# A change to a kernel

A Trainium2 kernel in Tile. Each change is traced through the code before it is run; then its result is given, and at the end why.

## The reference

~~~python
import jax, jax.numpy as jnp
from jax import lax
import numpy as np
D_MODEL = 1024
BATCH = 1
SEQ = 1024
DEPTH = 1
GRID_W = 64
HEAD_DIM = 64
D_MIX = D_MODEL
A_HEADS = 8
A_KV_HEADS = 2
B_HEADS = 8
A_WIDTH = A_HEADS * HEAD_DIM
A_KV_WIDTH = A_KV_HEADS * HEAD_DIM
B_WIDTH = B_HEADS * HEAD_DIM
SPLITS = (A_WIDTH, A_KV_WIDTH, A_KV_WIDTH, A_WIDTH, B_WIDTH, B_WIDTH, B_WIDTH, B_WIDTH)
D_IN = sum(SPLITS)
Q_BLOCK = 128
AXIS_DIM = HEAD_DIM // 2
ROPE_PAIRS = AXIS_DIM // 2
ROPE_THETA = 10000.0
NA_KH = 8
NA_KW = 16
NA_COL_BLOCK = 16
NA_BAND = NA_COL_BLOCK + NA_KW
EPS = 1e-6
kernel_name = "hymba_gqa_axialrope_natten_encoder"
def _rmsnorm(x, gain):
    x32 = x.astype(jnp.float32)
    y = x32 * lax.rsqrt(jnp.mean(x32 * x32, axis=-1, keepdims=True) + EPS)
    return (y * gain.astype(jnp.float32)).astype(x.dtype)
def _axial_rope_tables(seq, dtype):
    t = jnp.arange(seq, dtype=jnp.int32)
    row = (t // GRID_W).astype(jnp.float32)
    col = (t % GRID_W).astype(jnp.float32)
    inv = ROPE_THETA ** (-jnp.arange(ROPE_PAIRS, dtype=jnp.float32) * (2.0 / AXIS_DIM))
    ang_r = row[:, None] * inv[None, :]
    ang_c = col[:, None] * inv[None, :]
    ang = jnp.concatenate([ang_r, ang_r, ang_c, ang_c], axis=-1)
    return jnp.cos(ang)[:, None, :].astype(dtype), jnp.sin(ang)[:, None, :].astype(dtype)
def _rotate_half_axial(x):
    shp = x.shape
    xr = x.reshape(shp[:-1] + (2, 2, ROPE_PAIRS))
    x1 = xr[..., 0, :]
    x2 = xr[..., 1, :]
    return jnp.stack([-x2, x1], axis=-2).reshape(shp)
def _gqa_blocked(q, k, v):
    b, s, h, d = q.shape
    hk = k.shape[2]
    g = h // hk
    nb = s // Q_BLOCK
    qb = q.reshape(b, nb, Q_BLOCK, hk, g, d).transpose(1, 0, 2, 3, 4, 5)
    scale = d ** -0.5
    def block(qi):
        sc = jnp.einsum('bqkgd,bskd->bkgqs', qi, k).astype(jnp.float32) * scale
        p = jax.nn.softmax(sc, axis=-1).astype(v.dtype)
        return jnp.einsum('bkgqs,bskd->bqkgd', p, v)
    o = lax.map(block, qb)
    return o.transpose(1, 0, 2, 3, 4, 5).reshape(b, s, h * d)
def _neighbourhood_attn(q, k, v, rpb):
    b, s, h, d = q.shape
    rows = s // GRID_W
    kh = min(NA_KH, rows)
    n_cb = GRID_W // NA_COL_BLOCK
    qg = q.reshape(b, rows, GRID_W, h, d)
    kg = k.reshape(b, rows, GRID_W, h, d)
    vg = v.reshape(b, rows, GRID_W, h, d)
    c = np.arange(GRID_W)
    col_start = np.clip(c - NA_KW // 2, 0, GRID_W - NA_KW)
    band_start = np.clip(np.arange(n_cb) * NA_COL_BLOCK - NA_KW // 2, 0, GRID_W - NA_BAND)
    band_cols = band_start[:, None] + np.arange(NA_BAND)[None, :]
    qc = c.reshape(n_cb, NA_COL_BLOCK)
    qcs = col_start.reshape(n_cb, NA_COL_BLOCK)
    kc = band_cols[:, None, :]
    col_valid = (kc >= qcs[..., None]) & (kc < qcs[..., None] + NA_KW)
    col_idx = np.clip(kc - qc[..., None] + (NA_KW - 1), 0, 2 * NA_KW - 2)
    rpb_col = rpb[:, :, col_idx]
    mask = jnp.asarray(col_valid[:, :, None, :])
    scale = d ** -0.5
    def row_block(args):
        r, q_row = args
        r0 = jnp.clip(r - kh // 2, 0, rows - kh)
        k_rows = lax.dynamic_slice_in_dim(kg, r0, kh, axis=1)
        v_rows = lax.dynamic_slice_in_dim(vg, r0, kh, axis=1)
        k_band = jnp.take(k_rows, band_cols, axis=2)
        v_band = jnp.take(v_rows, band_cols, axis=2)
        qb = q_row.reshape(b, n_cb, NA_COL_BLOCK, h, d)
        sc = jnp.einsum('bjqhd,bkjchd->bhjqkc', qb, k_band).astype(jnp.float32) * scale
        row_idx = r0 + jnp.arange(kh) - r + (NA_KH - 1)
        bias = rpb_col[:, row_idx].transpose(0, 2, 3, 1, 4)
        sc = jnp.where(mask, sc + bias.astype(jnp.float32), -jnp.inf)
        p = jax.nn.softmax(sc, axis=(-2, -1)).astype(v.dtype)
        o = jnp.einsum('bhjqkc,bkjchd->bjqhd', p, v_band)
        return o.reshape(b, GRID_W, h * d)
    o = lax.map(row_block, (jnp.arange(rows), qg.transpose(1, 0, 2, 3, 4)))
    return o.transpose(1, 0, 2, 3).reshape(b, s, h * d)
def setup_inputs(seed: int = 0) -> dict:
    key = jax.random.key(seed)
    ks = jax.random.split(key, 9)
    x = jax.random.normal(ks[0], (BATCH, SEQ, D_MODEL), jnp.float32)
    norm_gain = 1.0 + 0.02 * jax.random.normal(ks[1], (DEPTH, D_MODEL), jnp.float32)
    w_in = jax.random.normal(ks[2], (DEPTH, D_MODEL, D_IN), jnp.float32) * D_MODEL ** -0.5
    q_norm_a = 1.0 + 0.02 * jax.random.normal(ks[3], (DEPTH, HEAD_DIM), jnp.float32)
    k_norm_a = 1.0 + 0.02 * jax.random.normal(ks[4], (DEPTH, HEAD_DIM), jnp.float32)
    na_rpb = 0.02 * jax.random.normal(ks[5], (DEPTH, B_HEADS, 2 * NA_KH - 1, 2 * NA_KW - 1), jnp.float32)
    w_out = jax.random.normal(ks[6], (DEPTH, D_MIX, D_MODEL), jnp.float32) * D_MIX ** -0.5
    final_norm_gain = 1.0 + 0.02 * jax.random.normal(ks[7], (D_MODEL,), jnp.float32)
    return {"x": x, "norm_gain": norm_gain, "w_in": w_in, "q_norm_a": q_norm_a,
            "k_norm_a": k_norm_a, "na_rpb": na_rpb, "w_out": w_out,
            "final_norm_gain": final_norm_gain}
def reference(x, norm_gain, w_in, q_norm_a, k_norm_a, na_rpb, w_out, final_norm_gain):
    b, s, _ = x.shape
    cos, sin = _axial_rope_tables(s, x.dtype)
    split_at = [int(v) for v in np.cumsum(SPLITS)[:-1]]
    for l in range(DEPTH):
        h = _rmsnorm(x, norm_gain[l])
        proj = h @ w_in[l]
        q_a, k_a, v_a, g_a, q_b, k_b, v_b, g_b = jnp.split(proj, split_at, axis=-1)
        q_a = _rmsnorm(q_a.reshape(b, s, A_HEADS, HEAD_DIM), q_norm_a[l])
        k_a = _rmsnorm(k_a.reshape(b, s, A_KV_HEADS, HEAD_DIM), k_norm_a[l])
        q_a = q_a * cos + _rotate_half_axial(q_a) * sin
        k_a = k_a * cos + _rotate_half_axial(k_a) * sin
        v_a = v_a.reshape(b, s, A_KV_HEADS, HEAD_DIM)
        o_a = _gqa_blocked(q_a, k_a, v_a) * jax.nn.silu(g_a)
        o_b = _neighbourhood_attn(q_b.reshape(b, s, B_HEADS, HEAD_DIM),
                                  k_b.reshape(b, s, B_HEADS, HEAD_DIM),
                                  v_b.reshape(b, s, B_HEADS, HEAD_DIM), na_rpb[l])
        o_b = o_b * jax.nn.silu(g_b)
        mixed = jnp.concatenate([o_a, o_b], axis=-1)
        x = x + mixed @ w_out[l]
    return _rmsnorm(x, final_norm_gain)
_drawn_inputs = setup_inputs
def setup_inputs(seed=0):
    import zlib
    import numpy as np
    out = dict(_drawn_inputs(seed))
    spreads = {}
    factors = {'norm_gain': 8.0,
     'q_norm_a': 8.0,
     'k_norm_a': 8.0,
     'na_rpb': 34.614,
     'final_norm_gain': 8.194}
    for name, (base, spread) in spreads.items():
        noise = np.random.default_rng([zlib.crc32(name.encode()), seed]).standard_normal(out[name].shape)
        drawn = base * np.exp(spread * noise) if base else spread * noise
        out[name] = __import__('jax').numpy.asarray(drawn.astype(out[name].dtype))
    for name, factor in factors.items():
        out[name] = (out[name] * factor).astype(out[name].dtype)
    return out
~~~

## The kernel

This version passes the check below. Parts that the changes do not touch are left out, as marked.

~~~python
from contextlib import ExitStack
import numpy as np
import concourse.bass as bass
import concourse.tile as tile
from concourse import mybir
from concourse._compat import with_exitstack
F32 = mybir.dt.float32
F16 = mybir.dt.float16
BF16 = mybir.dt.bfloat16
AF = mybir.ActivationFunctionType
OP = mybir.AluOpType
AX = mybir.AxisListType
PSUM = bass.MemoryType.PSUM
P = 128
KC = 8
NU = 8
GC = 256
NH = 8
D = 64
NX = 4
SKEW_A, SKEW_B = 4, 5
FILL_A = [(4, 4.2), (7, 3.4)]
FILL_A_END = 3
FILL_B = [(12, 3.4), (24, 3), (2, 2.5)]
FILL_B_END = 3
SPLIT_AT = (26, 27, 29, 31, 39, 55, 56)
PREP = {2: 4, 3: 0, 4: 2, 12: 0, 13: 0}
NEG = -1.0e38
EPS = 1e-6
LN_P = 14.0 * float(np.log(2.0))
AREA = 34816
SLOTS = {"both": (16384, 2048, 4), "qc": (24576, 2048, 2), "stg1": (28672, 2048, 3), "stg": (16384, 2048, 4),
         "t": (0, 1536, 5), "ptb": (7680, 1536, 5), "ob": (15360, 1024, 1), "th": (22528, 10240, 2), "y": (22528, 2048, 1),
         "p32": (AREA + 14336, 1536, 2)}
BIAS = {(0, 0): ("ar", 16384), (0, 1): ("rq", 8192), (1, 0): 0, (1, 1): 1}
KVA, QA, QB, KB, VB, GA, GB = 0, 1, 3, 5, 7, 11, 9
ROW0 = [min(max(r - 4, 0), 8) for r in range(16)]
class Flow:
    def __init__(self):
        self.slot = 0
        self.due = {}
        self.queue = []
        self.credit = 0.0
    def at(self, delay, pos, fn, *a):
        self.due.setdefault((self.slot + delay, pos), []).append((fn, a))
    def run(self, pos):
        for fn, a in self.due.pop((self.slot, pos), []):
            fn(*a)
    def add(self, *gens):
        self.queue += gens
    def fill(self, n):
        self.credit += n
        while self.credit >= 1.0 and self.queue:
            try:
                next(self.queue[0])
                self.credit -= 1.0
            except StopIteration:
                self.queue.pop(0)
        if not self.queue:
            self.credit = 0.0
    def step(self, n, first=None, second=None, last=None):
        self.run("pre")
        if first:
            first()
        self.run("mid")
        if second:
            second()
        self.run("post")
        self.fill(n)
        if last:
            last()
        self.run("end")
        self.slot += 1
@with_exitstack
def kernel_body(ctx: ExitStack, tc: tile.TileContext, x: bass.AP, w: bass.AP, wo: bass.AP,
                              gain_in: bass.AP, gain_out: bass.AP, qk_gain: bass.AP, rpb: bass.AP,
                              rope: bass.AP, colmask: bass.AP, headmask: bass.AP, out: bass.AP):
    nc = tc.nc
    act, dve, pool, pe, sp = nc.scalar, nc.vector, nc.gpsimd, nc.tensor, nc.sync
    one = ctx.enter_context(tc.tile_pool(name="one", bufs=1))
    wraw = ctx.enter_context(tc.tile_pool(name="wraw", bufs=2))
    whl = ctx.enter_context(tc.tile_pool(name="whl", bufs=2))
    tiny = ctx.enter_context(tc.tile_pool(name="tiny", bufs=8))
    ps_s = ctx.enter_context(tc.tile_pool(name="ps_s", bufs=2, space=PSUM))
    ps_v = ctx.enter_context(tc.tile_pool(name="ps_v", bufs=2, space=PSUM))
    ps_p = ctx.enter_context(tc.tile_pool(name="ps_p", bufs=2, space=PSUM))
    ctx.enter_context(tc.manual_schedule(engines={pe.engine}))
    fl = Flow()
    at = fl.at
    def dap(t, off, ap):
        return bass.AP(tensor=t.tensor, offset=t.offset + off, ap=ap)
    def rows_of(t, u, width, off, n):
        return dap(t, 8 * u * width + off, [[64 * width, 16], [width, 8], [1, n]])
    ar = one.tile([P, 17, 512], F32, name="ar").rearrange("p a b -> p (a b)")
    rq = one.tile([P, 9, 512], F32, name="rq").rearrange("p a b -> p (a b)")
    def carve(store, off, shape, dt):
        n = 4 if dt == F32 else 2
        t = store[:, off // 4:off // 4 + int(np.prod(shape)) * n // 4]
        t = t if n == 4 else t.bitcast(dt)
        if len(shape) == 1:
            return t
        names = "abcdef"[:len(shape)]
        return t.rearrange(f"p ({' '.join(names)}) -> p {' '.join(names)}", **dict(zip(names, shape)))
    def area(off, shape, dt):
        return carve(ar, off, shape, dt)
    turn = {}
    def slot(kind, shape, dt):
        off, size, n = SLOTS[kind]
        k = turn[kind] = turn.get(kind, -1) + 1
        off += k % n * size
        return area(off, shape[1:], dt) if off < AREA else carve(rq, off - AREA, shape[1:], dt)
    def w4(i, shape, dt, name):
        if i >= 4:
            return area((i - 4) * 4096, shape[1:], dt)
        return one.tile(shape, dt, tag=f"w{i}", name=name)
    def r6(i, shape, dt, name):
        if i >= 2:
            return carve(rq, (i - 2) * 6144, shape[1:], dt)
        return one.tile(shape, dt, tag=f"r{i}", name=name)
    def tn(name, n=1, tag="t"):
        return tiny.tile([P, n], F32, tag=tag, name=name)
    raw, wp, late, x2 = {}, {}, {}, {}
    def load_w(g):
        raw[g] = wraw.tile([P, KC, GC], F32, tag="raw", name=f"raw{g}")
        if g in gate:
            pool.tensor_copy(raw[g][:, 0, :1], xr[gate[g]][:, 1:])
        pool.dma_start(raw[g], w[g] if g < 13 else wo[g - 13])
    xts, gate = [], {}
    ones = area(0, [P], F32)[:1]
    grow = one.tile([P, 1024], F32, tag="gain", name="gain_i")[:1]
    gain = ps_s.tile([P, 1024], F32, tag="s", name="gain_p")
    dve.memset(ones, 1.0)
    mh = one.tile([P, NU], F32, name="mh")
    pool.memset(mh, -0.5)
    qkg = one.tile([P, 4, D], F32, name="qkg")
    def load_x(u):
        xts.append(w4(u % NX, [P, 1024], F32, f"x{u}"))
        (act if u == 0 else sp).dma_start(xts[u], rows_of(x, u, 1024, 0, 1024))
    sp.dma_start(grow, dap(gain_in, 0, [[1024, 1], [1, 1024]]))
    load_x(0)
    for c in range(2):
        cs = slice(c * 512, (c + 1) * 512)
        pe.matmul(gain[:, cs], ones, grow[:, cs], start=True, stop=True)
    raw[0] = wraw.tile([P, KC, GC], F32, tag="raw", name="raw0")
    for i in range(2):
        sp.dma_start(raw[0][:, 4 * i:4 * i + 4], w[0, :, 4 * i:4 * i + 4])
    load_x(1)
    raw[1] = wraw.tile([P, KC, GC], F32, tag="raw", name="raw1")
    def load_w1(*cs):
        for i in cs:
            sp.dma_start(raw[1][:, 2 * i:2 * i + 2], w[1, :, 2 * i:2 * i + 2])
    load_w1(*range(2))
    sm = one.tile([P, 96], F32, name="sm")
    S_, RC, EC = 0, 17, 34
    GX, GXI, GQ, GK, SCA = 51, 52, 53, 54, 55
    SCB, NSB, FB, VF = 56, 58, 60, 62
    G2 = 70
    NSA, SHA = 80, 81
    def col(i, n=1):
        return sm[:, i:i + n]
    def scale_gain():
        dve.tensor_reduce(out=col(GXI), in_=gain, axis=AX.X, op=OP.max, apply_absolute_value=True)
        dve.tensor_scalar(col(GXI), col(GXI), 1e-30, 2.0 ** -10, op0=OP.max, op1=OP.mult)
        dve.reciprocal(col(GX), col(GXI))
    tabs = one.tile([P, 4, NU, D], F32, tag="klo", name="tabs")
    def tables_in():
        sp.dma_start(qkg, dap(qk_gain, 0, [[0, P], [D, 4], [1, D]]))
        for k in range(2):
            sp.dma_start(tabs[:, k], rope[k])
    def tables():
        for k, dst in ((0, GQ), (2, GK)):
            dve.tensor_reduce(out=col(dst), in_=qkg[:, k, :], axis=AX.X, op=OP.max, apply_absolute_value=True)
            dve.tensor_scalar(col(dst), col(dst), 1e-30, 2.0 ** -12, op0=OP.max, op1=OP.mult)
        dve.tensor_tensor(col(SCA), col(GQ), col(GK), op=OP.mult)
        dve.tensor_scalar(col(SCA), col(SCA), 0.125, None, op0=OP.mult)
        dve.tensor_scalar(col(NSA), col(SCA), -1.0, None, op0=OP.mult)
        dve.tensor_scalar(col(SHA), col(SCA), 1e-30, -1.0 / LN_P, op0=OP.max, op1=OP.mult)
        dve.reciprocal(col(SHA), col(SHA))
        for dst in (GQ, GK):
            dve.reciprocal(col(dst), col(dst))
        for k in range(4):
            dve.tensor_scalar(qkg[:, k, :], qkg[:, k, :], col(GQ if k < 2 else GK), None, op0=OP.mult)
    def scale_tab(k):
        pool.tensor_tensor(tabs[:, k], tabs[:, k % 2], qkg[:, k:k + 1, :].to_broadcast([P, NU, D]), op=OP.mult)
    hT = [one.tile([P, KC, 1024], F16, tag=f"hT{i}", name=f"hT{i}") for i in range(2)]
    xhl, xr = {}, {}
    def x_sq(u, e):
        xhl[u] = one.tile([P, 2, 1024], F16, tag=f"m{u % 4}", name=f"xhl{u}")
        xr[u] = tn(f"xs{u}", 2, "xs")
        junk = xhl[u][:, 0].bitcast(BF16)
        if e is act:
            act.activation(junk, xts[u], AF.Square, accum_out=xr[u][:, :1])
        else:
            dve.tensor_tensor_reduce(out=junk, in0=xts[u], in1=xts[u], scale=1.0, scalar=0.0, op0=OP.mult,
                                     op1=OP.add, accum_out=xr[u][:, :1])
    def x_rs(u):
        t = xr[u]
        dve.tensor_scalar(t[:, :1], t[:, :1], 1.0 / 1024, EPS, op0=OP.mult, op1=OP.add)
        pool.tensor_tensor(t[:, 1:], t[:, :1], mh[:, :1], op=OP.pow)
        pool.tensor_tensor(t[:, 1:], t[:, 1:], col(GX), op=OP.mult)
    def x_y(u):
        dve.scalar_tensor_tensor(xts[u], xts[u], xr[u][:, 1:], gain, op0=OP.mult, op1=OP.mult)
        act.activation(xhl[u][:, 0], xts[u], AF.Copy)
        x_t(u, 0)
    def x_lo(u, e):
        e.tensor_tensor(xhl[u][:, 1], xts[u], xhl[u][:, 0], op=OP.subtract)
        x_t(u, 1)
    def x_t(u, i):
        sp.dma_start_transpose(hT[i][:, :, u * P:(u + 1) * P], xhl[u][:, i])
    ahead = []
    def proj_tile(name):
        return ahead.pop(0) if ahead else ps_p.tile([P, 2, GC], F32, tag="pj", name=name)
    wss = {}
    def prep_a(g):
        if g < 15:
            t = whl.tile([P, 2, KC, GC], F16, tag="whl", name=f"whl{g}")
        else:
            if g == 15:
                late["w"] = one.tile([P, 2, 2, KC, GC], F16, tag="hT0", name="whl15")
# ... lines 220 to 222 left out
        if g:
            act.activation(wp[g][0].bitcast(BF16), raw[g], AF.Square, accum_out=wss[g])
            return
        late["half"] = tn("wssh", 1, "ws")
        act.activation(wp[g][0][:, :4].bitcast(BF16), raw[g][:, :4], AF.Square, accum_out=late["half"])
    def prep_a2(g):
        dve.tensor_tensor_reduce(out=wp[g][0][:, 4:].bitcast(BF16), in0=raw[g][:, 4:], in1=raw[g][:, 4:], scale=1.0,
                                 scalar=late["half"], op0=OP.mult, op1=OP.add, accum_out=wss[g])
    def prep_b(g):
        pt = ahead.append(proj_tile(f"wt{g}")) or ahead[-1]
        top = [a.bitcast(BF16)[:, 1:2] for a in (mh[:, :1], wss[g])]
        pe.matmul(pt[:, 0, :1], top[0].to_broadcast([P, P]), top[1], start=True, stop=True)
        dve.tensor_scalar(wss[g], pt[:, 0, :1], -2.0 ** -27, 1e-30, op0=OP.mult, op1=OP.add)
        pool.tensor_tensor(col(S_ + g), wss[g], mh[:, :1], op=OP.pow)
    def prep_c(g):
        for i in range(0, KC, KC // 2):
            s = slice(i, i + KC // 2)
            act.activation(wp[g][0][:, s], raw[g][:, s], AF.Copy, scale=col(S_ + g))
    def prep_d(g):
        ready.add(g)
        n = KC if g == 0 else KC // 2
        for i in range(0, KC, n):
            s = slice(i, i + n)
            dve.scalar_tensor_tensor(wp[g][1][:, s], raw[g][:, s], col(S_ + g), wp[g][0][:, s], op0=OP.mult, op1=OP.subtract)
        if g > 1:
            prep_e(g)
        if g > 14:
            t = wraw.tile([P, 2, 1024], F32, tag="raw", name=f"x2{g}")
# ... lines 251 to 270 left out
    def prep(g):
        d = PREP.get(g, 1)
        at(d + 1, "pre", prep_a, g)
        at(d + 2, "mid", pend.append, g)
    def sums_now():
        while pend:
            g = pend.pop(0)
            prep_b(g)
            at(1, "pre", prep_c, g)
            at(1, "post", prep_d, g)
            if g + 2 < 17:
                at(2, "pre", load_w, g + 2)
    def fin_scales():
        for hh in range(2):
            t = col(SCB + hh)
            dve.tensor_tensor(t, col(RC + QB + hh), col(RC + KB + hh), op=OP.mult)
            dve.tensor_scalar(t, t, 2.0 ** 28 / 8, None, op0=OP.mult)
            dve.tensor_scalar(col(NSB + hh), t, -1.0, None, op0=OP.mult)
        dve.reciprocal(col(FB, 2), col(SCB, 2))
    def vfac():
        for hh in range(2):
            t = tn(f"vf{hh}", 1, "ws")
            dve.tensor_tensor(t, col(RC + VB + hh), col(G2 + hh), op=OP.mult)
            dve.tensor_scalar(col(VF + 4 * hh, 4), t.to_broadcast([P, 4]), 2.0 ** 14, None, op0=OP.mult)
    def chunks(ops, n, then=None):
        for i in range(0, len(ops), n):
            for o in ops[i:i + n]:
                pe.matmul(*o[0], **o[1])
            if i + n >= len(ops):
                (then or sums_now)()
            elif 2 * i + 2 * n == len(ops) == 24 and n == 3:
                sums_now()
            yield
    def proj_pair(g, up, lhs, evac):
        pt = proj_tile(f"pj{g}_{up}")
# ... lines 306 to 312 left out
        for i in range(2):
            ops = [((pt[:, i], lhs(a, k, 2 * up + i), b[:, k]), dict(start=n == 0, stop=n == 23))
                   for n, (k, a, b) in enumerate(seq)]
            yield from chunks(ops, 6, (lambda: evac(pt)) if i else None)
    def from_h(a, k, u):
        return hT[a][:, k, u * P:(u + 1) * P]
    kTa = r6(0, [P, NU, 3, P], F16, "kTa")
    va = r6(1, [P, NU, 2, 2, D], F16, "va")
    qTa = [carve(rq, 8192 * i, [NU, 4, P], F16) for i in range(2)]
    klo1 = carve(rq, 16384, [NU, P], F16)
    def norm_rope(g, up, src, nh, kq, done):
        n = 2 * nh
        s3 = src.rearrange("p a (h d) -> p a h d", d=D)
        if g == KVA:
            both = slot("both", [P, 2, 2, nh, D], F32)
        else:
            both = w4((0, 1, 8, 9)[up] if g == QA + 1 else 4 + up, [P, 2, 2, nh, D], F32, f"qn{g}_{up}")
        qn, t2 = both[:, 0], both[:, 1]
        sq = t2
        t = tiny.tile([P, 2, NU], F32, tag="t8", bufs=4, name=f"nt{g}_{up}")
        def a():
            act.activation(qn, s3, AF.Copy)
            act.activation(sq, s3, AF.Square)
        def b():
            dve.tensor_reduce(out=t[:, 0, :n], in_=sq.rearrange("p a h d -> p (a h) d"), axis=AX.X, op=OP.add)
            dve.tensor_scalar(t[:, 0, :n], t[:, 0, :n], 1.0 / D, col(EC + g), op0=OP.mult, op1=OP.add)
            pool.tensor_tensor(t[:, 1, :n], t[:, 0, :n], mh[:, :n], op=OP.pow)
        def c():
            rs = t[:, 1, :n].rearrange("p (a h) -> p a h", a=2)[:, :, :, None].to_broadcast([P, 2, nh, D])
            dve.tensor_tensor(qn, qn, rs, op=OP.mult)
            C = tabs[:, 2 * kq, 2 * up:2 * up + 2, None, :].to_broadcast([P, 2, nh, D])
            Sn = tabs[:, 2 * kq + 1, 2 * up:2 * up + 2, None, :].to_broadcast([P, 2, nh, D])
            for a0, b0 in ((0, 32), (32, 0)):
                pool.tensor_tensor(t2[:, :, :, a0:a0 + 32], qn[:, :, :, b0:b0 + 32], Sn[:, :, :, a0:a0 + 32],
                                   op=OP.mult)
            qc = slot("qc", [P, 2, nh, D], F32)
            dve.tensor_tensor(qc, qn, C, op=OP.mult)
            pool.tensor_tensor(qn, qc, t2, op=OP.add)
        at(1, "pre", a)
        at(1, "mid", b)
        at(1, "post", c)
        done(qn)
    def qa_gen(hh, up):
        def evac(pt):
            g = QA + hh
            stg = slot("stg1", [P, 2, 4, P], F16)
            a, b = (0, D) if hh == 0 else (D, 0)
            def fin(q):
                at(2, "pre", lambda: act.activation(stg[:, :, :, a:a + D], q, AF.Copy))
                at(2, "mid", lambda: dve.tensor_tensor(stg[:, :, :, b:b + D], q, stg[:, :, :, a:a + D], op=OP.subtract))
                def tr():
                    sp.dma_start_transpose(qTa[hh][:, 2 * up:2 * up + 2].rearrange("p i h t -> p (i h) t"),
                                           stg.rearrange("p i a b -> p (i a b)"))
                at(2, "post", tr)
            norm_rope(g, up, pt, 4, 0, fin)
        yield from proj_pair(QA + hh, up, from_h, evac)
    def kva_gen(up):
        def evac(pt):
            both = slot("stg1", [P, 8, P], F16)
            stg, stg_l = both[:, :6].rearrange("p (i a) b -> p i a b", a=3), both[:, 6:]
            vs = pt[:, :, P:].rearrange("p a (h d) -> p a h d", d=D)
            at(1, "pre", lambda: act.activation(va[:, 2 * up:2 * up + 2, :, 0, :], vs, AF.Copy, scale=2.0 ** -14))
            def vlo():
                for i in range(2):
                    dve.scalar_tensor_tensor(va[:, 2 * up + i, :, 1, :], vs[:, i], 2.0 ** -14,
                                             va[:, 2 * up + i, :, 0, :], op0=OP.mult, op1=OP.subtract)
            at(1, "mid", vlo)
            def fin(k):
                def hi():
                    act.activation(stg[:, :, :2, :D], k, AF.Copy)
                    act.activation(stg[:, :, :2, D:], k, AF.Copy)
                at(2, "pre", hi)
                def lo():
                    for h, to in ((0, stg[:, :, 2]), (1, stg_l)):
                        dve.tensor_tensor(to.rearrange("p i (e d) -> p i e d", d=D),
                                          k[:, :, h, None, :].to_broadcast([P, 2, 2, D]),
                                          stg[:, :, h].rearrange("p i (e d) -> p i e d", d=D), op=OP.subtract)
                at(2, "mid", lo)
                def tr():
                    sp.dma_start_transpose(kTa[:, 2 * up:2 * up + 2].rearrange("p i a t -> p (i a) t"),
                                           both[:, :6].rearrange("p a b -> p (a b)"))
                    sp.dma_start_transpose(klo1[:, 2 * up:2 * up + 2], stg_l.rearrange("p a b -> p (a b)"))
                at(2, "post", tr)
            norm_rope(KVA, up, pt[:, :, :P], 2, 1, fin)
        yield from proj_pair(KVA, up, from_h, evac)
    qTb = [[one.tile([P, 4, 4, P], F16, tag=f"q{i}{R}", name=f"qTb{i}{R}") for R in range(2)] for i in range(2)]
    khh = one.tile([P, NH, 1024], F16, tag="khh", name="khh")
    def qb_gen(hh, up):
        def evac(pt):
            stg = slot("stg", [P, 2, 2, 2, 2, D], F16)
            p4 = pt.rearrange("p a (h e d) -> p a h e d", e=2, d=D)
            def hi():
                for e in range(2):
                    act.activation(stg[:, :, :, e, e, :], p4[:, :, :, e, :], AF.Copy, scale=2.0 ** -14)
            def lo():
                for e in range(2):
                    for i in range(2):
                        dve.scalar_tensor_tensor(stg[:, i, :, e, 1 - e, :], p4[:, i, :, e, :], 2.0 ** -14,
                                                 stg[:, i, :, e, e, :], op0=OP.mult, op1=OP.subtract)
                j = 2 * up % 4
                sp.dma_start_transpose(qTb[hh][up // 2][:, j:j + 2].rearrange("p j h t -> p (j h) t"),
                                       stg.rearrange("p i a b c d -> p (i a b c d)"))
            at(1, "pre", hi)
            at(1, "mid", lo)
        yield from proj_pair(QB + hh, up, from_h, evac)
    khs = {}
    def kb_gen(hh, pr, R):
        if "klo" not in late:
            late["klo"] = one.tile([P, 4, 1024], F16, tag="klo", name="klo")
        klo = late["klo"]
        hi, lo = wp[KB + hh]
        pt = proj_tile(f"kb{hh}_{pr}_{R}").rearrange("p a b -> p (a b)")
# ... lines 425 to 429 left out
        def evac():
            if R == 0:
                khs[0] = slot("stg", [P, 1024], F16)
            kt = khs[0]
            cs = slice(R * 512, (R + 1) * 512)
            pp = 2 * hh + pr
            at(1, "pre", lambda: act.activation(kt[:, cs], pt, AF.Copy, scale=2.0 ** -14))
            at(1, "mid", lambda: dve.scalar_tensor_tensor(klo[:, pp, cs], pt, 2.0 ** -14, kt[:, cs],
                                                          op0=OP.mult, op1=OP.subtract))
            if R == 1:
                def cp():
                    for e in range(2):
                        for half in range(2):
                            sp.dma_start(khh[half * D:(half + 1) * D, 2 * pp + e], kt[e * D:(e + 1) * D])
                at(1, "post", cp)
        yield from chunks(ops, 3, evac)
    vb = [carve(rq, 0, [NU, 4, 2, D], F16), area(24576, [NU, 4, 2, D], F16)]
    def vb_gen(hh, up):
        def evac(pt):
            v = vb[hh][:, 2 * up:2 * up + 2]
            p4 = pt.rearrange("p a (h d) -> p a h d", d=D)
            at(1, "pre", lambda: act.activation(v[:, :, :, 0, :], p4, AF.Copy, scale=2.0 ** -14))
            def lo():
                for i in range(2):
                    dve.scalar_tensor_tensor(v[:, i, :, 1, :], p4[:, i], 2.0 ** -14, v[:, i, :, 0, :],
                                             op0=OP.mult, op1=OP.subtract)
            at(1, "mid", lo)
        yield from proj_pair(VB + hh, up, from_h, evac)
    mixA, mixB = {}, {}
    def g_gen(g, up, mix, cols, isb):
        def evac(pt):
            th = slot("th", [P, 2, GC], F32)
            at(1, "pre", lambda: act.activation(th, pt, AF.Tanh, scale=col(G2 + g - GB)))
            m = mix[up][:, :, cols]
            def mul():
                if isb:
                    dve.scalar_tensor_tensor(m, th, 1.0, pt, op0=OP.add, op1=OP.mult)
                    ready.add((up, cols.start))
                    return
                dve.scalar_tensor_tensor(th, th, 1.0, pt, op0=OP.add, op1=OP.mult)
                dve.scalar_tensor_tensor(m, th, col(G2 + g - GB), m, op0=OP.mult, op1=OP.mult)
                ready.add(("a", up, cols.start))
            at(1, "mid", mul)
            if g == GA + 1 and up == 3:
                at(1, "post", alloc_x2)
        yield from proj_pair(g, up, from_h, evac)
    def group(g, gens):
        def first(gen):
            prep(g + 1)
            yield from gen
        return [first(gens[0]) if g < 16 else gens[0], *gens[1:]]
    pv, sums, pts, hls = {}, {}, {}, {}
    def a_qk(i, hh, u, h):
        s = ps_s.tile([P, 1024], F32, tag="s", name=f"s{hh}_{u}_{h}")
        q = qTa[hh][:, u, h]
        for c in range(2):
            pe.matmul(s[:, c * 512:(c + 1) * 512], q, kTa[:, 4 * c:4 * c + 4, hh], start=True, stop=False)
        for c in range(2):
            pe.matmul(s[:, c * 512:(c + 1) * 512], q, klo1[:, 4 * c:4 * c + 4] if hh else kTa[:, 4 * c:4 * c + 4, 2],
                      start=False, stop=True)
        if h == 0:
            sums[hh, u] = tn(f"sum{hh}_{u}", 4, "sum")
        nm = tn(f"nm{hh}_{u}_{h}")
        hl = w4(2 + i % 3, [P, 2, 1024], F16, f"p{hh}_{u}_{h}")
        p32 = w4(i % 2, [P, 1024], F32, f"p32{hh}_{u}_{h}")
        dve.tensor_tensor_reduce(out=p32, in0=s, in1=col(SHA).to_broadcast([P, 1024]), scale=col(NSA), scalar=3e38,
                                 op0=OP.add, op1=OP.min, accum_out=nm)
        act.activation(hl[:, 0], s, AF.Exp, bias=nm, scale=col(SCA))
        act.activation(p32, s, AF.Exp, bias=nm, scale=col(SCA), accum_out=sums[hh, u][:, h:h + 1])
        hls[hh, u, h] = (hl, p32)
    def a_lo(i, hh, u, h):
        hl, p32 = hls.pop((hh, u, h))
        dve.tensor_tensor(hl[:, 1], p32, hl[:, 0], op=OP.subtract)
        if i % 4 == 3:
            pt = one.tile([P, 16, P], F16, tag="gain", name=f"pt{hh}_{u}_{h}")
        else:
            pt = w4(5 + i % 4, [P, 16, P], F16, "pt")
        sp.dma_start_transpose(pt, hl.rearrange("p a b -> p (a b)"))
        pts[hh, u, h] = pt
    def a_pv(i, hh, u, h):
        if h == 0:
            pv[hh, u] = ps_v.tile([P, 512], F32, tag="pv", name=f"pv{hh}_{u}")[:, :4 * D].rearrange("p (h d) -> p h d", d=D)
        o = pv[hh, u][:, h]
        pt = pts.pop((hh, u, h))
        for kt in range(8):
            pe.matmul(o, pt[:, kt], va[:, kt, hh, 0], start=kt == 0, stop=False)
            pe.matmul(o, pt[:, kt], va[:, kt, hh, 1], start=False, stop=False)
            pe.matmul(o, pt[:, 8 + kt], va[:, kt, hh, 0], start=False, stop=kt == 7)
        if h == 3:
            def evac():
                sm4 = sums[hh, u]
                dve.reciprocal(sm4, sm4)
                dve.tensor_scalar(sm4, sm4, col(RC + KVA), 2.0 ** 14, op0=OP.mult, op1=OP.mult)
                m = mixA[u // 2][:, u % 2, hh * GC:(hh + 1) * GC].rearrange("p (h d) -> p h d", d=D)
                dve.tensor_tensor(m, pv[hh, u], sm4[:, :, None].to_broadcast([P, 4, D]), op=OP.mult)
            at(1, "mid", evac)
    bias = {}
    masks = (colmask, headmask)
    def load_bias(ty, hh):
        to = BIAS[ty, hh]
        b = bias[ty, hh] = (r6(to, [P, 4, 384], F32, f"bias{hh}") if isinstance(to, int) else
                            carve({"ar": ar, "rq": rq}[to[0]], to[1], [4, 384], F32))
        m = slot("th", [P, 384], F32)
        sp.dma_start(b, rpb[hh])
        sp.dma_start(m, masks[ty])
        dve.scalar_tensor_tensor(b, b, col(FB + hh), m[:, None, :].to_broadcast([P, 4, 384]), op0=OP.mult, op1=OP.add)
    def keys(u):
        a = max(u - 1, 0)
        return a, min(u + 1, NU - 1) - a + 1
    banks = []
    def bank(kind):
        if not banks:
            two = [ps_s.tile([P, 2, 512], F32, tag="s", name=f"sb{i}") for i in range(2)]
            banks.extend(t[:, i] for t in two for i in range(2))
            banks.extend(ps_v.tile([P, 512], F32, tag="pv", name=f"pvb{i}") for i in range(2))
        k = turn[kind] = turn.get(kind, -1) + 1
        return banks[k % 4 if kind == "sb" else 4 + k % 2]
    sbs = {}
    def b_scores(u, hs):
        a, n = keys(u)
        ks = slice(a * P, (a + n) * P)
        q = {h: qTb[h // 4][u // 4][:, u % 4, h % 4] for h in hs}
        for h in hs:
            sbs[u, h] = bank("sb")[:, :n * P]
            pe.matmul(sbs[u, h], q[h], khh[:, h, ks], start=True, stop=False)
        for h in hs:
            r = slice(h % 2 * D, h % 2 * D + D)
            pe.matmul(sbs[u, h], q[h][r], late["klo"][r, h // 2, ks], start=False, stop=True)
    def b_qk(i, u, h):
        hh, h4i = divmod(h, 4)
        a, n = keys(u)
        w = n * P
        if h % 2 == 0:
            b_scores(u, (h, h + 1))
        s = sbs.pop((u, h))
        if h == 0:
            sums["b", u] = tn(f"sumb{u}", NH, "sumb")
        t, p32 = slot("t", [P, w], F32), slot("p32", [P, w], F32)
        hl = t.bitcast(F16).rearrange("p (a b) -> p a b", a=2)
        b = bias[int(0 < u < NU - 1), hh][:, h4i, (a - u + 1) * P:(a - u + 1 + n) * P]
        mx = tn(f"mx{u}_{h}")
        dve.tensor_tensor_reduce(out=t, in0=s, in1=b, scale=1.0, scalar=-3e38,
                                 op0=OP.add, op1=OP.max, accum_out=mx)
        dve.tensor_scalar(mx, mx, col(NSB + hh), LN_P, op0=OP.mult, op1=OP.add)
        act.activation(p32, t, AF.Exp, bias=mx, scale=col(SCB + hh), accum_out=sums["b", u][:, h:h + 1])
        act.activation(hl[:, 0], t, AF.Exp, bias=mx, scale=col(SCB + hh))
        hls["b", u, h] = (hl, p32)
    def b_lo(i, u, h):
        hl, t = hls.pop(("b", u, h))
        dve.tensor_tensor(hl[:, 1], t, hl[:, 0], op=OP.subtract)
        pt = slot("ptb", [P, 2 * keys(u)[1], P], F16)
        sp.dma_start_transpose(pt, hl.rearrange("p a b -> p (a b)"))
        pts["b", u, h] = pt
    def b_pv(i, u, h):
        hh = h // 4
# ... lines 585 to 588 left out
        pt = pts.pop(("b", u, h))
# ... lines 590 to 593 left out
        if h % 4 == 3:
            def evac():
                assert (u // 2, hh * GC) in ready
                s4 = sums["b", u][:, 4 * hh:4 * hh + 4]
                dve.reciprocal(s4, s4)
                dve.tensor_tensor(s4, s4, col(VF + 4 * hh, 4), op=OP.mult)
                ot = slot("ob", [P, 4, D], F32)
                dve.tensor_tensor(ot, pv["b", u, hh], s4[:, :, None].to_broadcast([P, 4, D]), op=OP.mult)
                m = mixB[u // 2][:, u % 2, hh * GC:(hh + 1) * GC].rearrange("p (h d) -> p h d", d=D)
                pool.tensor_tensor(m, m, ot, op=OP.mult)
                ready.add(("b", u, hh))
            at(1, "mid", evac)
    mT, rws, osp = {}, {}, {}
    def mixed(u):
        return mixA[u // 2][:, u % 2], mixB[u // 2][:, u % 2]
    def os_a(u):
        assert all({("b", u, c), ("a", u // 2, c * GC)} <= ready for c in range(2))
        t = rws[u] = tn(f"os{u}", 4, "os")
        hl = one.tile([P, 2, 1024], F16, tag=f"q{u % 2}0", name=f"mhl{u}")
        osp[u] = [hl[:, 0], hl[:, 1]]
        for i, m in enumerate(mixed(u)):
            act.activation(osp[u][0][:, i * 512:(i + 1) * 512].bitcast(BF16), m, AF.Square, accum_out=t[:, i:i + 1])
        dve.tensor_tensor(t[:, 0:1], t[:, 0:1], t[:, 1:2], op=OP.add)
        dve.tensor_scalar(t[:, 0:1], t[:, 0:1], 2.0 ** -30, 1e-36, op0=OP.mult, op1=OP.add)
        pool.tensor_tensor(t[:, 2:3], t[:, 0:1], mh[:, :1], op=OP.pow)
    def os_b(u):
        t, (hi, lo) = rws[u], osp[u]
        for i, m in enumerate(mixed(u)):
            act.activation(hi[:, i * 512:(i + 1) * 512], m, AF.Copy, scale=t[:, 2:3])
        dve.reciprocal(t[:, 3:4], t[:, 2:3])
        for i, m in enumerate(mixed(u)):
            c = slice(i * 512, (i + 1) * 512)
            dve.scalar_tensor_tensor(lo[:, c], m, t[:, 2:3], hi[:, c], op0=OP.mult, op1=OP.subtract)
    def os_c(u):
        mT[u] = [m.bitcast(F16).rearrange("p (a b) -> p a b", b=P) for m in mixed(u)]
        for k in range(2):
            sp.dma_start_transpose(mT[u][k], osp[u][k])
    def alloc_x2():
        c = one.tile([P, 4, 1024], F32, tag="hT1", name="x2b")
        for u in range(4):
            x2[u] = c[:, u]
        load_x2(0)
        load_x2(1)
    def more_x2():
        for u in (2, 3):
            pool.tensor_copy(x2[u][:, :1], x2[1][:, :1])
            load_x2(u)
    def load_x2(u):
        pool.dma_start(x2[u], rows_of(x, u, 1024, 0, 1024))
    def out_gen(jobs, done=()):
        pt = proj_tile(f"po{jobs[0][0]}_{jobs[0][1]}")
        rw = tn(f"rw{jobs[0][0]}_{jobs[0][1]}", 2, "rw")
        def add():
            for i, (u, g) in enumerate(jobs):
                cs = slice((g - 13) * GC, (g - 12) * GC)
                dve.scalar_tensor_tensor(x2[u][:, cs], pt[:, i], rw[:, i:i + 1], x2[u][:, cs], op0=OP.mult, op1=OP.add)
        def then():
            at(1, "mid", add)
            if jobs[-1] == (1, 13):
                at(1, "post", more_x2)
            for u, h in done:
                at(1, "post", fin_a, u, h)
                if h:
                    at(1, "post", fin_b, u)
        for i, (u, g) in enumerate(jobs):
            dve.tensor_tensor(rw[:, i:i + 1], rws[u][:, 3:4], col(RC + g), op=OP.mult)
# ... lines 660 to 662 left out
            yield from chunks([((pt[:, i], l, r), dict(start=n == 0, stop=n == 23))
                               for n, (l, r) in enumerate(seq)], 6, then if i == len(jobs) - 1 else None)
    fts = {}
    def fin_a(u, h):
        if h == 0:
            fts[u] = (tn(f"of{u}", 4, "of"), slot("y", [P, 2, 512], BF16))
        t, y = fts[u]
        act.activation(y[:, h], x2[u][:, h * 512:(h + 1) * 512], AF.Square, accum_out=t[:, h:h + 1])
    def fin_b(u):
        t = fts[u][0]
        dve.tensor_tensor(t[:, 2:3], t[:, 0:1], t[:, 1:2], op=OP.add)
        dve.tensor_scalar(t[:, 2:3], t[:, 2:3], 1.0 / 1024, EPS, op0=OP.mult, op1=OP.add)
        pool.tensor_tensor(t[:, 3:], t[:, 2:3], mh[:, :1], op=OP.pow)
        for h in range(2):
            cs = slice(h * 512, (h + 1) * 512)
            dve.scalar_tensor_tensor(x2[u][:, cs], x2[u][:, cs], t[:, 3:], gout[:, cs], op0=OP.mult, op1=OP.mult)
            (act if u == 7 and h else sp).dma_start(rows_of(out, u, 1024, h * 512, 512), x2[u][:, cs])
    UP = range(4)
    PAIR = 8.0
    with tc.manual_schedule(engines={act.engine, dve.engine, pool.engine, sp.engine}):
        x_sq(0, act)
        scale_gain()
# ... lines 685 to 697 left out
        prep_a(1)
        x_lo(1, pool)
        prep_d(0)
        tables_in()
# ... lines 702 to 752 left out
    def bias_gen():
        at(8, "pre", load_bias, 0, 0)
        return
        yield
# ... lines 757 to 759 left out
    for up in UP:
        mixA[up] = one.tile([P, 2, 512], F32, tag=f"m{up}", name=f"mA{up}")
    def run_units(units, skew, qk, lo, pvf, n, hooks=None, drain=True):
        m = len(units)
        for i in range(m + (skew if drain else 0)):
            first = (lambda: qk(i, *units[i])) if i < m else None
            second = (lambda: lo(i - 1, *units[i - 1])) if 1 <= i <= m else None
            last = (lambda: pvf(i - skew, *units[i - skew])) if i >= skew else None
            if hooks:
                hooks(i)
            fl.step(n(i), first, second, last)
    ua = [(hh, u, h) for hh in range(2) for u in range(NU) for h in range(4)]
    def rates(head, rest):
        per = [r for n, r in head for _ in range(n)]
        return lambda i: per[i] if i < len(per) else rest
# ... lines 775 to 778 left out
    gout = one.tile([P, 1024], F32, tag="gain", name="gain_o")
# ... lines 780 to 787 left out
    def hooks(i):
        for k, (ty, hh) in enumerate(((0, 1), (1, 0), (1, 1))):
            if i == k:
                load_bias(ty, hh)
# ... lines 792 to 795 left out
    def out_row(u):
        last = ([out_gen([(u, 15), (u, 16)], [(u, 1)])] if u < NU - 1 else
                [out_gen([(u, 15)]), out_gen([(u, 16)], [(u, 1)])])
        return out_gen([(u, 13), (u, 14)], [(u, 0)]), *last
    def hooks2(i):
        hooks(i)
        for u, k in enumerate(SPLIT_AT):
            if i - SKEW_B == k:
                at(1, "post", os_a, u)
                at(2, "pre", os_b, u)
                at(3, "pre", os_c, u)
# ... lines 807 to 818 left out
    for _ in range(3):
        fl.step(0)
def _columns():
    perm = np.array([a * 32 + h * 16 + i for h in range(2) for a in range(2) for i in range(16)])
    qa = np.concatenate([h * 64 + perm for h in range(8)])
    ka = 512 + np.concatenate([h * 64 + perm for h in range(2)])
    va = np.arange(640, 768)
    seg = lambda a: np.arange(a, a + 512)
    cols = np.concatenate([ka, va, qa, seg(1280), seg(1792), seg(2304), seg(2816), seg(768)])
    return cols, perm
# ... lines 829 to 844 left out
def _spread_bias(rpb):
    dr = np.clip(np.arange(16)[None] - np.arange(16)[:, None] + 7, 0, 14)
    dc = (np.arange(24)[None] - np.arange(8)[:, None] + 7).reshape(8, 3, 8)
    b = rpb[:, dr[:, None, None, :, None], dc[None, :, :, None, :]]
    return b.reshape(2, 4, 128, 384).transpose(0, 2, 1, 3)
def _layout(x, norm_gain, w_in, q_norm_a, k_norm_a, na_rpb, w_out, final_norm_gain):
    cols, perm = _columns()
    rope, cm = _shape_tables()
    swap = np.concatenate([perm[32:], perm[:32]])
    w = np.asarray(w_in)[0][:, cols].reshape(8, 128, 13, 256).transpose(2, 1, 0, 3)
    wo = np.asarray(w_out)[0].reshape(8, 128, 4, 256).transpose(2, 1, 0, 3)
    q, k = np.asarray(q_norm_a)[0], np.asarray(k_norm_a)[0]
    return {
        "x": np.asarray(x)[0], "w": w, "wo": wo, "gain_in": np.asarray(norm_gain)[0],
        "gain_out": np.asarray(final_norm_gain), "qk_gain": np.stack([q[perm], q[swap], k[perm], k[swap]]),
        "rpb": _spread_bias(np.asarray(na_rpb)[0]), "rope": rope, "colmask": cm[:, :384], "headmask": cm[:, 384:],
    }
_INS = ["x", "w", "wo", "gain_in", "gain_out", "qk_gain", "rpb", "rope", "colmask", "headmask"]
_OUTS = [((1, 1024, 1024), "float32")]
def kernel(**inputs):
# ... lines 865 to 871 left out
    for name in _INS:
        a = np.ascontiguousarray(laid[name])
        arrays[f"in_{name}_dram"] = a
        args.append(nc.dram_tensor(f"in_{name}_dram", a.shape, _mybir.dt.from_np(a.dtype), kind="ExternalInput").ap())
    for i, (shape, dtype) in enumerate(_OUTS):
        dt = _mybir.dt.from_np(np.dtype(dtype))
        args.append(nc.dram_tensor(f"out_{i}_dram", shape, dt, kind="ExternalOutput").ap())
# ... lines 879 to 884 left out
~~~

## The check

Each version is built for the chip and then run in the instruction-level simulator with its race detector on. The run must end, and the outputs must be finite and agree with the reference within bounds. A version can fail by a data race, a semaphore race, a deadlock, NaN or inf, wrong values, a read of memory that it has not written, or a refusal by the build. The simulator fills memory that was never written with NaN and refuses most reads of bytes that still belong to an earlier tile. Tile gives a tile its slot at its first write; tiles of one tag take their slots in the order in which the code first writes them, while other ready work may be reordered; a deadlock over slots is found when the kernel is built.

## Change 1, to the kernel above

~~~diff
--- before.py
+++ after.py
@@ -29,10 +29,11 @@
 EPS = 1e-6
 LN_P = 14.0 * float(np.log(2.0))
 AREA = 34816
-SLOTS = {"both": (16384, 2048, 4), "qc": (24576, 2048, 2), "stg1": (28672, 2048, 3), "stg": (16384, 2048, 4),
-         "t": (0, 1536, 5), "ptb": (7680, 1536, 5), "ob": (15360, 1024, 1), "th": (22528, 10240, 2), "y": (22528, 2048, 1),
+RING = 5
+SLOTS = {"both": (16384, 2048, 4), "qc": (24576, 2048, 2), "stg1": (28672, 2048, 3), "stg": (18432, 2048, 3),
+         "t": (0, 1536, 5), "ptb": (7680, 1536, 5), "ob": (15360, 1024, 1), "th": (16384, 16384, 2), "y": (16384, 2048, 1),
          "p32": (AREA + 14336, 1536, 2)}
-BIAS = {(0, 0): ("ar", 16384), (0, 1): ("rq", 8192), (1, 0): 0, (1, 1): 1}
+BIAS = {(0, 0): ("ar", 18432), (0, 1): ("rq", 8192), (1, 0): 0, (1, 1): 1}
 KVA, QA, QB, KB, VB, GA, GB = 0, 1, 3, 5, 7, 11, 9
 ROW0 = [min(max(r - 4, 0), 8) for r in range(16)]
 class Flow:
@@ -91,7 +92,7 @@
         return bass.AP(tensor=t.tensor, offset=t.offset + off, ap=ap)
     def rows_of(t, u, width, off, n):
         return dap(t, 8 * u * width + off, [[64 * width, 16], [width, 8], [1, n]])
-    ar = one.tile([P, 17, 512], F32, name="ar").rearrange("p a b -> p (a b)")
+    ar = one.tile([P, 25, 512], F32, name="ar").rearrange("p a b -> p (a b)")
     rq = one.tile([P, 9, 512], F32, name="rq").rearrange("p a b -> p (a b)")
     def carve(store, off, shape, dt):
         n = 4 if dt == F32 else 2
@@ -102,7 +103,7 @@
         names = "abcdef"[:len(shape)]
         return t.rearrange(f"p ({' '.join(names)}) -> p {' '.join(names)}", **dict(zip(names, shape)))
     def area(off, shape, dt):
-        return carve(ar, off, shape, dt)
+        return carve(ar, off + 16384, shape, dt)
     turn = {}
     def slot(kind, shape, dt):
         off, size, n = SLOTS[kind]
@@ -110,9 +111,7 @@
         off += k % n * size
         return area(off, shape[1:], dt) if off < AREA else carve(rq, off - AREA, shape[1:], dt)
     def w4(i, shape, dt, name):
-        if i >= 4:
-            return area((i - 4) * 4096, shape[1:], dt)
-        return one.tile(shape, dt, tag=f"w{i}", name=name)
+        return carve(ar, i * 4096, shape[1:], dt)
     def r6(i, shape, dt, name):
         if i >= 2:
             return carve(rq, (i - 2) * 6144, shape[1:], dt)
@@ -124,7 +123,14 @@
         raw[g] = wraw.tile([P, KC, GC], F32, tag="raw", name=f"raw{g}")
         if g in gate:
             pool.tensor_copy(raw[g][:, 0, :1], xr[gate[g]][:, 1:])
-        pool.dma_start(raw[g], w[g] if g < 13 else wo[g - 13])
+        src = w[g] if g < 13 else wo[g - 13]
+        if g < 5:
+            pool.dma_start(raw[g], src)
+            return
+        for i in range(4):
+            k = slice(2 * i, 2 * i + 2)
+            issue = lambda k=k: pool.dma_start(raw[g][:, k], src[:, k])
+            at(i, "pre", issue) if i else issue()
     xts, gate = [], {}
     ones = area(0, [P], F32)[:1]
     grow = one.tile([P, 1024], F32, tag="gain", name="gain_i")[:1]
@@ -490,12 +496,12 @@
         if h == 0:
             sums[hh, u] = tn(f"sum{hh}_{u}", 4, "sum")
         nm = tn(f"nm{hh}_{u}_{h}")
-        hl = w4(2 + i % 3, [P, 2, 1024], F16, f"p{hh}_{u}_{h}")
-        p32 = w4(i % 2, [P, 1024], F32, f"p32{hh}_{u}_{h}")
-        dve.tensor_tensor_reduce(out=p32, in0=s, in1=col(SHA).to_broadcast([P, 1024]), scale=col(NSA), scalar=3e38,
-                                 op0=OP.add, op1=OP.min, accum_out=nm)
-        act.activation(hl[:, 0], s, AF.Exp, bias=nm, scale=col(SCA))
+        o = 4096 * (i % RING)
+        hl, p32 = carve(ar, o, [2, 1024], F16), carve(ar, o + 2048, [1024], F32)
+        dve.tensor_tensor_reduce(out=hl[:, 1].bitcast(BF16), in0=s, in1=col(SHA).to_broadcast([P, 1024]), scale=col(NSA),
+                                 scalar=3e38, op0=OP.add, op1=OP.min, accum_out=nm)
         act.activation(p32, s, AF.Exp, bias=nm, scale=col(SCA), accum_out=sums[hh, u][:, h:h + 1])
+        act.activation(hl[:, 0], p32, AF.Copy)
         hls[hh, u, h] = (hl, p32)
     def a_lo(i, hh, u, h):
         hl, p32 = hls.pop((hh, u, h))
@@ -503,7 +509,7 @@
         if i % 4 == 3:
             pt = one.tile([P, 16, P], F16, tag="gain", name=f"pt{hh}_{u}_{h}")
         else:
-            pt = w4(5 + i % 4, [P, 16, P], F16, "pt")
+            pt = carve(ar, 4096 * RING + 2048 + 4096 * (i % 4), [16, P], F16)
         sp.dma_start_transpose(pt, hl.rearrange("p a b -> p (a b)"))
         pts[hh, u, h] = pt
     def a_pv(i, hh, u, h):
@@ -527,8 +533,10 @@
     masks = (colmask, headmask)
     def load_bias(ty, hh):
         to = BIAS[ty, hh]
+        if not bias:
+            turn["th"] = 0
         b = bias[ty, hh] = (r6(to, [P, 4, 384], F32, f"bias{hh}") if isinstance(to, int) else
-                            carve({"ar": ar, "rq": rq}[to[0]], to[1], [4, 384], F32))
+                            (area(to[1], [4, 384], F32) if to[0] == "ar" else carve(rq, to[1], [4, 384], F32)))
         m = slot("th", [P, 384], F32)
         sp.dma_start(b, rpb[hh])
         sp.dma_start(m, masks[ty])
~~~

### Trace

1. The diff, in order.
 - Constants: RING = 5. "stg" moves to (18432, 2048, 3), "th" to (16384, 16384, 2), "y" to 16384, and bias (0,0) to ar 18432.
 - `ar` grows from 17 to 25 rows of 2048 bytes. `area` adds 16384.
 - `w4` becomes `carve(ar, i * 4096, ...)`, so tags w0 to w3 go away.
 - `load_w` splits the DMA in four for g >= 5.
 - `a_qk`: `hl` and `p32` are carved at `o` and `o + 2048`; the reduce's junk output goes to `hl[:, 1]` as BF16; the hi half is now a Copy of `p32`.
 - `a_lo`: `pt` moves to `4096 * RING + 2048 + 4096 * (i % 4)`.
 - `load_bias`: resets `turn["th"]` and goes through `area`.

2. Space. The old `ar` has 17*512*4 = 34816 bytes, plus four tags of 4096 = 16384, which makes 51200. The new `ar` has 25*2048 = 51200. The sum is unchanged. `w4(i)` for i >= 4 was area (i-4)*4096; with the new base it is ar i*4096, the same mapping. The highest `area` use is "th" slot 1, 32768+2048 = 34816, plus 16384 = 51200: inside.

3. Phase B offsets (area bytes). "t" takes 0 to 7680, "ptb" 7680 to 15360, "ob" 15360 to 16384, "th" slot 0 and "y" 16384 to 18432, bias (0,0) 18432 to 24576 (4*384*4 = 6144), and `vb[1]` 24576 to 32768. "th" slot 1 follows at 32768 to 34816. These sit edge to edge. "stg" at 18432 with three slots also ends at 24576; its three slots are reused through tracked accesses.

4. `load_w` pieces. The lambda binds `k` by default; `g` and `src` are locals of one call. The four pieces cover KC = 8 in twos, at slots 0 to 3 after the call. Could `prep_a(g)` be emitted before the last piece? `load_w(g + 2)` is set two slots after `sums_now` for g, while `prep_a(g + 2)` follows the start of group g+1's generators, plus `d + 1` slots. The exact interval rests on the fill order, partly left out, so no fault can be shown here.

5. Operands in `a_qk`. The reduce writes 1024 BF16 elements to SBUF `hl[:, 1]`, 2048 bytes at o+2048, with one PSUM input `s` and one SBUF input, which is legal. Then `act.activation(p32, s, AF.Exp, ...)` writes o+2048 to o+6144, over that junk, which nobody reads. Then `act.activation(hl[:, 0], p32, AF.Copy)` writes o to o+2048. The ACT Copy reads what ACT wrote just before; Tile places the wait. Within a unit the bytes are in order.

6. `a_lo`: `hl[:, 1]` = `p32` - `hl[:, 0]`, output at o+2048+2k and fp32 input at o+2048+4k. Does the in-place overlap break it? The Trainium skill's VectorE page says that `tensor_tensor` has no 2-port mode, and mixed widths exclude 2x_1P, so the stream ascends one element at a time. Element k's write falls at or below its own read, and only on inputs already consumed. This holds within one unit.

7. Between units. The slot stride is 4096, but a unit spans 6144 bytes: hl o..o+4096 and p32 o+2048..o+6144. Unit 0: hl[:,0] 0..2048, p32 2048..6144. Unit 1 (o = 4096): hl[:,0] 4096..6144, p32 6144..10240. So the upper half of p32 of unit 0, fp32 elements 512 to 1023, lies on hl[:,0] of unit 1. Is p32 of unit 0 dead by then?

8. The order is given by `run_units` and `Flow.step`: `first` is `qk(i, ...)`, `second` is `lo(i - 1, ...)`, and `step` calls `first()` before `second()`. Step 0 issues `a_qk(0)`. Step 1 issues `a_qk(1)`, with its Copy into 4096..6144, and only then `a_lo(0)`, which reads p32 of unit 0 over 2048..6144. The diff does not alter this order. Tile orders overlapping accesses as the code issues them, so the subtract is made to wait for the Copy. No race arises, but elements 512 to 1023 read as unit 1's fp16 hi values.

9. Middle and last trips. Unit 6: o = 4096, p32 6144..10240; unit 7: hl[:,0] 8192..10240, written before `a_lo(6)`. Unit 63: slot 3, with no unit after it. Units with i % 5 == 4 have p32 at 18432..22528, and slot 0's hl ends at 4096, so they are clean. Four of five units are damaged. Before the change, `p32` had its own two buffers w0/w1, disjoint from `hl` in w2 to w4; that separation is what was lost.

10. What values come out? The bias puts the largest p at 2^14, fp16 pattern 0x7400. Two fp16 values now form one fp32 word, the odd-key one in the upper half. 0x7400xxxx as fp32 has exponent field 232, about 2^105. Any odd key with p >= 8 (fp16 exponent field 18 or more) gives an fp32 exponent field of 144 or more, at least 2^17, above fp16's range. Over thousands of rows the maximum often falls on an odd key. The subtract writes fp16, so this overflows to infinity unless the conversion saturates, which the Trainium skill does not say. `a_pv` multiplies it with `va`: infinity, or NaN where signs meet, in `pv`, then in `mixA` and the output. With saturation the low part would be 65504, still far off.

11. `pt`. The base is 22528; indices 0 to 2 end at 34816, clear of the ring's last p32, which ends at 22528. "stg" starts at ar 34816: clear. "th" slot 0 is ar 32768..34816, over `pt` index 2 (30720..34816). Whether a gate projection runs while that pt is live depends on the left-out group order; left open, and not needed.

12. Weighing. The space sum, the phase B offsets and the in-unit overlap close. The certain fault is p32's upper half under the next unit's hi half, written one call before `a_lo` reads it, on every schedule. Tile orders these accesses, which makes a race unlikely; the bytes belong to one written tile `ar`, so the not-written rule does not fire. The likeliest first sign is infinity or NaN from the fp16 low part, with finite wrong values as the alternative if the conversion saturates.

Verdict before the run: it produces NaN or inf (chance of passing: 3 in 100).

### Result

The version produced NaN or inf.

~~~text
NonfiniteError: ar_78 has 100 nonfinite elements, 0.03814697265625%
~~~

## Trying a fix

Steps 7 to 10 found this. The 0.03814697265625% of the message makes its 100 elements part of 262144, the size of one `[P, 2, 1024]` `hl` or one `[P, 16, P]` `pt`, both carved in `ar`. The repair tried here keeps neighbouring units out of neighbouring slots.

~~~diff
--- before.py
+++ after.py
@@ -497,5 +497,5 @@
             sums[hh, u] = tn(f"sum{hh}_{u}", 4, "sum")
         nm = tn(f"nm{hh}_{u}_{h}")
-        o = 4096 * (i % RING)
+        o = 4096 * (3 * i % RING)
         hl, p32 = carve(ar, o, [2, 1024], F16), carve(ar, o + 2048, [1024], F32)
         dve.tensor_tensor_reduce(out=hl[:, 1].bitcast(BF16), in0=s, in1=col(SHA).to_broadcast([P, 1024]), scale=col(NSA),
~~~

Slots now run 0, 3, 1, 4, 2. The slot above unit i belongs to units i - 3 and i + 2. `a_lo(i - 3)` has read its data before `p32` of unit i lands there, and unit i + 2 writes only after `a_lo(i)`. The ring still ends at 22528, so no total changes. The remaining risk is a projection in left-out lines whose "th" slot 0, or `w4(8)` for `QA + 1`, meets a live `pt` of index 2, or `w4(1)` meets unit 0. Chance of passing: 84 in 100.

The patched version passed the check.

The run confirms that moving neighbouring units apart in the ring passes; it was not run on a chip. The patch cures the fault: code order now puts each subtract's reads before the next write to its bytes. It gives up no part of the change and no space, and adds no wait by hand. The meetings that the forecast names with `w4(8)`, `w4(1)` and "th" rest on left-out lines; none failed the check.

## Why change 1 failed

The deciding rule is code order. `Flow.step` runs `first()`, which is `a_qk(i)`, before `second()`, which is `a_lo(i - 1)`, and Tile keeps overlapping accesses of `ar` in that order. It protects the bytes from a race, not from being overwritten too early. The unchanged kernel kept `p32` in `w4(i % 2)`, apart from `hl`.

A chip would run the same order and subtract from overwritten words: wrong there too, not run.

The trace in hindsight. The forecast was right. Step 8 decided it, with the overlap from step 7 and the overflow arithmetic from step 10. The byte ranges, 0x7400 giving exponent field 232, and field 144 for p of 8 recount correctly.

The result settles step 10's doubt for the simulator: its fp16 conversion did not saturate; the chip's was not run. The remark on how often the maximum falls on an odd key was a guess, and step 9's last-unit claim leans on left-out calls to `run_units`.

Steps 4 and 11 stopped at left-out lines. The patched version keeps the same `load_w` pieces and the same `pt` and "th" bytes, so neither stops this check.

To carry over. When buffers are packed into a ring whose stride is smaller than one unit's span, list the bytes that each unit shares with the units in the neighbouring slots and check, in emission order, that the older unit's last read of them is issued before the newer unit's write to them.
